# A change to a kernel

A Trainium2 kernel in Tile. Each change is traced through the code before it is run; then its result is given, and at the end why.

## The inputs

From the reference program:

~~~python
D_MODEL = 1024
BATCH = 1
SEQ = 256
DEPTH = 1
RG_WIDTH = D_MODEL
RG_BLOCKS = 8
RG_CONV = 4
RG_C = 8.0
SG_WIDTH = D_MODEL
SG_GROUPS = 8
SG_CHUNK = 128
ATT_HEADS = 8
HEAD_DIM = D_MODEL // ATT_HEADS
ATT_WIDTH = ATT_HEADS * HEAD_DIM
MOBA_BLOCK = 256
MOBA_TOPK = 3
Q_CHUNK = 16
D_FF = 3 * D_MODEL
FFN_CONV = 3
LN_EPS = 1e-5
DEEPNORM_ALPHA = (2 * DEPTH) ** 0.25
DEEPNORM_BETA = (8 * DEPTH) ** -0.25
NEG = -1e30
IN_WIDTHS = (RG_WIDTH, RG_WIDTH, SG_WIDTH, SG_WIDTH, ATT_WIDTH, ATT_WIDTH, ATT_WIDTH,
             D_MODEL, D_MODEL, D_MODEL)
D_IN = sum(IN_WIDTHS)
IN_SPLITS = tuple(sum(IN_WIDTHS[:i]) for i in range(1, len(IN_WIDTHS)))
kernel_name = "hybrid_rglru_gmlp_moba_deepnorm"
_first_inputs = setup_inputs
_narrow_inputs = setup_inputs
~~~

The reference program's inputs, by name, type and shape:

~~~text
x: float32 [1, 256, 1024]
w_in: float32 [1, 1024, 10240]
conv_rg_w: float32 [1, 4, 1024]
conv_rg_b: float32 [1, 1024]
w_rgate: float32 [1, 8, 128, 128]
b_rgate: float32 [1, 1024]
w_igate: float32 [1, 8, 128, 128]
b_igate: float32 [1, 1024]
lru_lambda: float32 [1, 1024]
sgu_ln_g: float32 [1, 1024]
sgu_ln_b: float32 [1, 1024]
w_spatial: float32 [1, 8, 128, 128]
b_spatial: float32 [1, 8, 128]
w_out: float32 [1, 1024, 1024]
ln_mix_g: float32 [1, 1024]
ln_mix_b: float32 [1, 1024]
w_ffn_up: float32 [1, 1024, 6144]
conv_ffn_w: float32 [1, 3, 3072]
conv_ffn_b: float32 [1, 3072]
w_ffn_down: float32 [1, 3072, 1024]
ln_ffn_g: float32 [1, 1024]
ln_ffn_b: float32 [1, 1024]
~~~

## The kernel

This version passes the check below. Parts that the changes do not touch are left out, as marked.

~~~python
from contextlib import ExitStack
import concourse.bass as bass
import concourse.tile as tile
from concourse import mybir
from concourse._compat import with_exitstack
F32 = mybir.dt.float32
F32R = mybir.dt.float32r
AF = mybir.ActivationFunctionType
ALU = mybir.AluOpType
PE = mybir.EngineType.PE
P = 128
D = 1024
S = 256
KT = D // P
H = 8
HD = 128
DFF = 3 * D
ALPHA = 2.0**0.25
EPS = 1e-5
NEG = -1e30
SCALE = HD**-0.5
PACK = [("cw", 32), ("cb", 8), ("br", 8), ("bi", 8), ("lam", 8), ("fw", 72), ("fb", 24)]
PCOL = {}
_at = 0
for _n, _w in PACK:
    PCOL[_n] = _at
    _at += _w
NPACK = _at
LOOK = 3
@with_exitstack
def trunk_kernel(ctx: ExitStack, tc, xT, x, w_in, wrg, wsT, w_out, w_up, w_down, rows, packed, out):
# ... lines 32 to 38 stand in the diff
    tmp = ctx.enter_context(tc.tile_pool(name="tmp", bufs=2))
    small = ctx.enter_context(tc.tile_pool(name="small", bufs=4))
    psa = ctx.enter_context(tc.tile_pool(name="psa", bufs=4, space=bass.MemoryType.PSUM))
    psb = ctx.enter_context(tc.tile_pool(name="psb", bufs=4, space=bass.MemoryType.PSUM))
    def U(name, shape=(P, KT, S), dt=F32):
        return up.tile(list(shape), dt, name=name, tag="U")
    def split(src, hi, lo):
        nc.scalar.copy(hi, src)
        nc.vector.tensor_sub(lo, src, hi.bitcast(F32))
    chunks = []
    def chunk(src):
        chunks.append(src)
# ... lines 51 to 70 stand in the diff
    steps = []
    def step(pe, chunk_ids=(), post=None):
        steps.append((tuple(chunk_ids), pe, post))
    def passes(wh, wl, ah, al):
        return ((wh, ah), (wh, al), (wl, ah))
    par = const.tile([P, NPACK], F32, name="par")
# ... lines 77 to 88 stand in the diff
        nc.gpsimd.memset(ident, 0.0)
        nc.gpsimd.affine_select(out=ident, in_=ident, compare_op=ALU.not_equal, fill=1.0, base=0,
                                pattern=[[-1, P]], channel_multiplier=1)
        nc.gpsimd.memset(mask, 0.0)
        for o in (0, 256):
# ... lines 94 to 99 stand in the diff
        nc.scalar.activation(t[1], t[0], AF.Exp, scale=-1.0)
        nc.vector.tensor_scalar(t[0], t[1], 2.0, None, op0=ALU.add)
        nc.vector.reciprocal(t[2], t[0])
        nc.vector.tensor_mul(t[0], t[1], t[2])
        nc.vector.tensor_mul(t[1], t[0], t[0])
        nc.vector.tensor_scalar(t[2], t[1], 1.0 / 15.0, None, op0=ALU.mult)
        for c in (13, 11, 9, 7, 5, 3):
            nc.vector.scalar_tensor_tensor(t[2], t[2], 1.0 / c, t[1], op0=ALU.add, op1=ALU.mult)
        nc.vector.scalar_tensor_tensor(t[3], t[2], 1.0, t[0], op0=ALU.add, op1=ALU.mult)
        nc.vector.tensor_scalar(t[0], lam, -1.0, 0.0, op0=ALU.mult, op1=ALU.max)
        nc.vector.scalar_tensor_tensor(t[1], t[3], 2.0, t[0], op0=ALU.mult, op1=ALU.add)
        nc.vector.tensor_scalar(sp8, t[1], 8.0, None, op0=ALU.mult)
        nc.vector.tensor_scalar(nsp8, t[1], -8.0, None, op0=ALU.mult)
    def load_row(dst, i):
        nc.sync.dma_start(dst, rows[i : i + 1, :].broadcast_to([P, D]))
    def stats(y, name, n):
        st = small.tile([P, n, 6], F32, name=f"st_{name}", tag="st")
        w = D // n
        return st, (lambda i: nc.vector.bn_stats(st[:, i, :], y[:, i * w : (i + 1) * w]))
    def aggregate(st, name):
        mv = small.tile([P, 2], F32, name=f"mv_{name}", tag="mv")
        ve = small.tile([P, 1], F32, name=f"ve_{name}", tag="ve")
        rs = small.tile([P, 1], F32, name=f"rs_{name}", tag="rs")
        nc.vector.bn_aggr(mv, st)
        nc.vector.tensor_scalar(ve, mv[:, 1:2], EPS, None, op0=ALU.add)
        nc.gpsimd.tensor_tensor(rs, ve, half[:, 0:1], op=ALU.pow)
        return mv, rs
    def normalise(dst, y, mv, rs, g, b):
        nc.vector.scalar_tensor_tensor(dst, y, mv[:, 0:1], g, op0=ALU.subtract, op1=ALU.mult)
        nc.vector.scalar_tensor_tensor(dst, dst, rs, b, op0=ALU.mult, op1=ALU.add)
    def fm_pe(c, dst, cols=slice(0, S), first=False):
        def pe():
            hi, lo = (t.rearrange("p (k m) -> p k m", k=KT) for t in ready[c])
            a_h, a_l = acts
            for j in range(2):
                n = 0
                for w, a in passes(hi, lo, a_h, a_l):
                    for k in range(KT):
                        nc.tensor.matmul(dst[:, j, cols], w[:, k, j * P : (j + 1) * P], a[:, k, cols],
                                         start=(n == 0), stop=(n == 3 * KT - 1))
# ... lines 140 to 158 stand in the diff
        return pool.tile([P, 2, S], F32, name=name, tag="ps")
    def flat(t):
        return t.rearrange("p a b -> p (a b)")
    A_X, A_G, S_U, S_V, Q_, K_, V_, G_A, G_S, G_M = range(10)
    def wi(group, c):
# ... lines 164 to 212 stand in the diff
        nc.scalar.activation(dst, src, AF.Identity, bias=pcol(bname, f), scale=w(taps - 1))
        for d in range(1, taps):
            nc.vector.scalar_tensor_tensor(dst[:, d:], src[:, : S - d], w(taps - 1 - d), dst[:, d:],
                                           op0=ALU.mult, op1=ALU.add)
    xc = {}
    def ax_step(c):
        i = wi(A_X, c)
        def pe():
            cur["p"] = p = bank(f"p_ax{c}")
            fm_pe(i, p)()
        def post():
            p = cur["p"]
            if c == 0:
                xc["f"] = U("xc")
                xc["h"] = U("xch", dt=F32R)
                xc["l"] = U("xcl", dt=F32R)
            for j in range(2):
                conv(xc["f"][:, 2 * c + j, :], p[:, j, :], "cw", "cb", 2 * c + j, 8, 4)
            s = slice(2 * c, 2 * c + 2)
            split(xc["f"][:, s, :], xc["h"][:, s, :], xc["l"][:, s, :])
        step(pe, [i], post)
    gu = {}
    def su_step(c):
        i = wi(S_U, c)
        def pe():
            cur["p"] = p = bank(f"p_su{c}")
            fm_pe(i, p)()
        def post():
            if c == 0:
                gu["f"] = U("gu")
            nc.scalar.activation(gu["f"][:, 2 * c : 2 * c + 2, :], cur["p"], AF.Gelu_apprx_tanh)
        step(pe, [i], post)
    def mix_step(c):
        def pe():
            p = psb.tile([P, 2, 2, P], F32, name=f"p_mix{c}", tag="ps")
            cur["pm"] = p
# ... lines 249 to 258 stand in the diff
            b = ws["b"][:, g].rearrange("p (j t) -> p j t", j=2)
            t = tmp.tile([P, 2, 2, P], F32, name=f"mix{c}", tag="t0")
            for n in range(2):
                nc.vector.tensor_add(t[:, :, n, :], p[:, :, n, :], b)
            ys = gu["f"][:, 2 * c : 2 * c + 2, :]
            nc.vector.tensor_mul(ys, ys, t.rearrange("p j n t -> p j (n t)"))
        step(pe, [], post)
    ga = {}
    def ag_step(c):
        i = wi(A_G, c)
        def pe():
            cur["p"] = p = bank(f"p_ag{c}")
            fm_pe(i, p)()
        def post():
            if c == 0:
                ga["f"] = U("ga")
            nc.scalar.activation(ga["f"][:, 2 * c : 2 * c + 2, :], cur["p"], AF.Gelu_apprx_tanh)
        step(pe, [i], post)
    ri = {}
    def ri_step(g):
        def pe():
            cur["pr"] = p = bank(f"p_ri{g}", psb)
            for m in range(2):
                ops = passes(rg["h"], rg["l"], xc["h"], xc["l"])
                for n, (w, a) in enumerate(ops):
                    nc.tensor.matmul(p[:, m, :], w[:, m, g, :], a[:, g, :], start=(n == 0), stop=(n == 2))
        def post():
            p = cur["pr"]
            if g == 0:
                ri["r"] = U("r")
                ri["i"] = U("i")
            nc.scalar.activation(ri["r"][:, g, :], p[:, 0, :], AF.Sigmoid, bias=pcol("br", g))
            nc.scalar.activation(ri["i"][:, g, :], p[:, 1, :], AF.Sigmoid, bias=pcol("bi", g))
            nc.vector.tensor_mul(ri["i"][:, g, :], ri["i"][:, g, :], xc["f"][:, g, :])
        step(pe, [], post)
    def recur():
        r, ix = ri["r"], ri["i"]
        t = U("th")
        for g in range(KT):
            nc.scalar.activation(t[:, g, :], r[:, g, :], AF.Tanh, scale=sp8[:, g : g + 1])
        for g in range(KT):
            nc.scalar.activation(r[:, g, :], r[:, g, :], AF.Exp, scale=nsp8[:, g : g + 1])
        sq = U("sq")
        for q in range(4):
            s = slice(2 * q, 2 * q + 2)
            nc.vector.tensor_mul(sq[:, s, :], r[:, s, :], r[:, s, :])
            nc.vector.scalar_tensor_tensor(t[:, s, :], sq[:, s, :], 1.0, t[:, s, :], op0=ALU.add, op1=ALU.mult)
        nc.scalar.activation(t, t, AF.Sqrt)
        for g in range(KT):
            nc.vector.tensor_mul(t[:, g, :], t[:, g, :], ix[:, g, :])
            nc.vector.tensor_tensor_scan(sq[:, g, :], r[:, g, :], t[:, g, :], 0.0, op0=ALU.mult, op1=ALU.add)
            nc.vector.tensor_mul(ga["f"][:, g, :], ga["f"][:, g, :], sq[:, g, :])
    sgm = {}
    def gm_step(c):
        i = wi(G_M, c)
        def pe():
            cur["p"] = p = bank(f"p_gm{c}")
            fm_pe(i, p)()
        def post():
            if c == 0:
                sgm["f"] = U("sgm")
            nc.scalar.activation(sgm["f"][:, 2 * c : 2 * c + 2, :], cur["p"], AF.Sigmoid)
        step(pe, [i], post)
    av = {}
    def v_step(c):
# ... lines 324 to 336 stand in the diff
        i = wi(Q_ if which == "q" else K_, c)
        def pe():
            cur["p"] = p = bank(f"p_{which}{c}")
            fm_pe(i, p)()
        def post():
            if which == "q":
                qk[c] = U(f"qk{c}", (P, 4, 2, S), F32R)
# ... lines 344 to 350 stand in the diff
        def pe():
            cur["s"] = []
# ... lines 353 to 362 stand in the diff
            pr = tmp.tile([P, 2, 384], F32, name=f"prob{c}", tag="prob")
            mx = small.tile([P, 2, 2], F32, name=f"mx{c}", tag="mx")
            sm = small.tile([P, 2, 2], F32, name=f"sm{c}", tag="sm")
            parts = ((0, slice(0, P)), (1, slice(P, 384)))
            for j in range(2):
                for t, s in parts:
                    nc.vector.tensor_tensor_reduce(out=pr[:, j, s], in0=cur["s"][j][:, s], in1=mask[:, s], scale=1.0,
                                                   scalar=NEG, op0=ALU.add, op1=ALU.max,
                                                   accum_out=mx[:, j, t : t + 1])
            nc.vector.tensor_scalar(mx, mx, -SCALE, None, op0=ALU.mult)
            for j in range(2):
                for t, s in parts:
                    nc.scalar.activation(pr[:, j, s], pr[:, j, s], AF.Exp, scale=SCALE,
                                         bias=mx[:, j, t : t + 1], accum_out=sm[:, j, t : t + 1])
            nc.vector.reciprocal(sm, sm)
            for j in range(2):
                for t, s in parts:
                    nc.vector.tensor_scalar(pr[:, j, s], pr[:, j, s], sm[:, j, t : t + 1], None, op0=ALU.mult)
            prob[c] = pr
        step(pe, [], post)
    probT = {}
    def trans_step(c):
        def pe():
            cur["t"] = []
            for j in range(2):
                p = psb.tile([P, 384], F32, name=f"p_t{c}{j}", tag="ps")
                cur["t"].append(p)
# ... lines 390 to 412 stand in the diff
        step(pe, [], post)
    mg = {}
    def ga_step(c):
        i = wi(G_A, c)
        def pe():
            cur["p"] = p = bank(f"p_ga{c}")
            fm_pe(i, p)()
        def post():
# ... lines 421 to 428 stand in the diff
        def pe():
            cur["p"] = p = bank(f"p_gs{c}")
            fm_pe(i, p)()
        def post():
            if c == 0:
                mg["h"] = U("mgh", dt=F32R)
                mg["l"] = U("mgl", dt=F32R)
            s = slice(2 * c, 2 * c + 2)
# ... lines 437 to 442 stand in the diff
    res = {}
    def load_mix_rows():
        res["x"] = U("xres", (P, 2, D))
        nc.sync.dma_start(res["x"], x.rearrange("(t p) d -> p t d", p=P))
        res["gb"] = U("gbm", (P, 2, D))
# ... lines 448 to 565 stand in the diff
        sv_step(c)
    post_only(load_ws)
    ax_step(0)
    ax_step(1)
    post_only(load_rg)
    ax_step(2)
    ax_step(3)
    su_step(0)
    su_step(1)
    mix_step(0)
    su_step(2)
    mix_step(1)
    su_step(3)
    mix_step(2)
    ag_step(0)
    mix_step(3)
# ... lines 582 to 587 stand in the diff
        if c < 3:
            gm_step(c + 1)
    v_step(0)
    post_only(recur)
    for c in range(1, 4):
        v_step(c)
# ... lines 594 to 652 stand in the diff
        for c in ids:
            done = max(done, seen.index(c) + 1)
        while at < len(seen) and at < done + LOOK:
            prep(seen[at])
            at += 1
            if at == 1:
                setup()
        pe()
        if post:
            post()
_OUT = (1, 256, 1024)
def kernel(**inputs):
    import numpy as np
    import concourse.bacc as bacc
    from concourse.bass_utils import run_bass_kernel_spmd
    a = {k: np.asarray(v) for k, v in inputs.items()}
    def cont(v):
        return np.ascontiguousarray(v)
    def cols(w):
        n = w.shape[1] // 256
        return cont(w.reshape(KT, P, n, 256).transpose(2, 1, 0, 3)).reshape(n, P, 2048)
    def krows(w):
        n = w.shape[0] // 256
        return cont(w.reshape(n, 2, P, D).transpose(0, 2, 1, 3)).reshape(n, P, 2048)
    def per(v):
# ... lines 678 to 680 left out
    pack = {"cw": a["conv_rg_w"][0], "cb": a["conv_rg_b"], "br": a["b_rgate"], "bi": a["b_igate"],
            "lam": a["lru_lambda"], "fw": a["conv_ffn_w"][0], "fb": a["conv_ffn_b"]}
    arrays = {
        "xT": cont(x.T.reshape(KT, P, S).transpose(1, 0, 2)),
        "x": cont(x),
        "w_in": cols(a["w_in"][0]),
        "wrg": cont(np.stack([a["w_rgate"][0], a["w_igate"][0]]).transpose(2, 0, 1, 3)).reshape(P, 2048),
        "wsT": cont(a["w_spatial"][0].transpose(2, 0, 1)),
        "w_out": krows(a["w_out"][0]),
        "w_up": cols(a["w_ffn_up"][0]),
        "w_down": krows(a["w_ffn_down"][0]),
        "rows": cont(np.stack([a["sgu_ln_g"][0], a["sgu_ln_b"][0], a["b_spatial"][0].reshape(-1),
                               a["ln_mix_g"][0], a["ln_mix_b"][0], a["ln_ffn_g"][0], a["ln_ffn_b"][0]])),
        "packed": cont(np.concatenate([per(pack[n]) for n, _ in PACK], axis=1)),
# ... lines 695 to 698 left out
    for name, v in arrays.items():
        named[f"in_{name}"] = v
        args.append(nc.dram_tensor(f"in_{name}", v.shape, mybir.dt.from_np(v.dtype), kind="ExternalInput").ap())
    args.append(nc.dram_tensor("out_0", (S, D), F32, kind="ExternalOutput").ap())
# ... lines 703 to 706 left out
~~~

## The check

Each version is built for the chip and then run in the instruction-level simulator with its race detector on. The run must end, and the outputs must be finite and agree with the reference within bounds. A version can fail by a data race, a semaphore race, a deadlock, NaN or inf, wrong values, a read of memory that it has not written, or a refusal by the build. The simulator fills memory that was never written with NaN and refuses most reads of bytes that still belong to an earlier tile. Tile gives a tile its slot at its first write; tiles of one tag take their slots in the order in which the code first writes them, while other ready work may be reordered; a deadlock over slots is found when the kernel is built. The race detector takes semaphore waits and drains, with what follows from them, as order. Queue order serves between TensorE's matmuls and transposes, except in the row-tile case below; on another engine it does not order a compute instruction's write after an earlier compute instruction's read, whatever the distance. It also counts as data races, when nothing orders them, two engines on one PSUM bank and 32-partition quadrant, reads included; two matmuls from different row tiles of one tiling mode into one bank and quadrant; and two Pool instructions in which different Q7 cores both read or both write the same 16 partitions, the cores being counted from each operand's start partition. A wait on an engine's compute instruction covers its earlier compute instructions. Most reads of SBUF or PSUM bytes last written under another tensor's name are refused, padding included.

## Change 1, to the kernel above

~~~diff
--- before.py
+++ after.py
@@ -32,7 +32,7 @@
     nc = tc.nc
     ctx.enter_context(tc.manual_schedule(engines={PE}))
     const = ctx.enter_context(tc.tile_pool(name="const", bufs=1))
-    raws = ctx.enter_context(tc.tile_pool(name="raws", bufs=3))
+    raws = ctx.enter_context(tc.tile_pool(name="raws", bufs=5))
     his = ctx.enter_context(tc.tile_pool(name="his", bufs=4))
     los = ctx.enter_context(tc.tile_pool(name="los", bufs=4))
     up = ctx.enter_context(tc.tile_pool(name="up", bufs=10))
@@ -51,20 +51,26 @@
         return len(chunks) - 1
     ready = {}
     def prep(i):
-        raw = raws.tile([P, 2048], F32, name=f"raw{i}", tag="raw")
         hi = his.tile([P, 2048], F32R, name=f"hi{i}", tag="hi")
         lo = los.tile([P, 2048], F32R, name=f"lo{i}", tag="lo")
-        nparts = 4 if i == 0 else 1
-        w = 2048 // nparts
-        for q in range(nparts):
-            s = slice(q * w, (q + 1) * w)
-            nc.sync.dma_start(raw[:, s], chunks[i][:, s])
-            if i == 0:
-                s4 = slice(2 * q, 2 * q + 2)
-                nc.scalar.dma_start(x_raw[:, s4, :], xT[:, s4, :])
-                split(x_raw[:, s4, :], xh[:, s4, :], xl[:, s4, :])
-            split(raw[:, s], hi[:, s], lo[:, s])
         ready[i] = (hi, lo)
+        raw = [raws.tile([P, 1024], F32, name=f"raw{i}{h}", tag="raw") for h in range(2)]
+        if i > 0:
+            for h in range(2):
+                s = slice(1024 * h, 1024 * h + 1024)
+                nc.sync.dma_start(raw[h], chunks[i][:, s])
+                split(raw[h], hi[:, s], lo[:, s])
+            return
+        at = 0
+        for n in (1, 1, 2, 2, 1, 1):
+            s4 = slice(at, at + n)
+            s = slice(at * S, (at + n) * S)
+            r = raw[at // 4][:, at % 4 * S : (at % 4 + n) * S]
+            at += n
+            nc.sync.dma_start(x_raw[:, s4, :], xT[:, s4, :])
+            nc.sync.dma_start(r, chunks[i][:, s])
+            split(x_raw[:, s4, :], xh[:, s4, :], xl[:, s4, :])
+            split(r, hi[:, s], lo[:, s])
     x_raw = U("x_raw")
     xh = const.tile([P, KT, S], F32R, name="xh")
     xl = const.tile([P, KT, S], F32R, name="xl")
@@ -77,12 +83,18 @@
     ident = const.tile([P, P], F32, name="ident")
     mask = const.tile([P, 384], F32, name="mask")
     half = const.tile([P, 2], F32, name="half")
-    z8 = const.tile([P, 8], F32, name="z8")
+    idle = const.tile([P, P], mybir.dt.bfloat16, name="idle")
     sp8 = const.tile([P, 8], F32, name="sp8")
     nsp8 = const.tile([P, 8], F32, name="nsp8")
     def pcol(name, i, n=1):
         c = PCOL[name] + i
         return par[:, c : c + n]
+    def start():
+        nc.vector.memset(idle, 0.0)
+        nc.scalar.activation(half, idle[:, :2], AF.Gelu_apprx_tanh)
+        p = psb.tile([P, 512], F32, name="p_idle", tag="ps")
+        for _ in range(32):
+            nc.tensor.matmul(p[:, :P], idle, idle, start=True, stop=True)
     def setup():
         nc.sync.dma_start(par, packed)
         nc.gpsimd.memset(half, -0.5)
@@ -94,6 +106,7 @@
             nc.gpsimd.affine_select(out=mask[:, o : o + P], in_=mask[:, o : o + P],
                                     compare_op=ALU.is_ge, fill=NEG, base=0,
                                     pattern=[[-1, P]], channel_multiplier=1)
+    def softplus():
         lam = pcol("lam", 0, 8)
         t = [small.tile([P, 8], F32, name=f"sp{k}", tag=f"sp{k}", bufs=1) for k in range(4)]
         nc.vector.scalar_tensor_tensor(t[0], lam, -1.0, lam, op0=ALU.mult, op1=ALU.max)
@@ -140,19 +153,16 @@
                         n += 1
         acts = cur["acts"]
         return pe
+    def tm_mm(c, dst, tok, ks, acts):
+        hi, lo = (t.rearrange("p (k m) -> p k m", k=KT) for t in ready[c])
+        for m, (w, a) in enumerate(passes(hi, lo, *acts)):
+            for k in ks:
+                nc.tensor.matmul(dst, a[:, k, tok * P : (tok + 1) * P], w[:, k, :],
+                                 start=(ks[0] == 0 and m == 0 and k == 0),
+                                 stop=(ks[-1] == KT - 1 and m == 2 and k == KT - 1))
     def tm_pe(c, dst):
-        def pe():
-            hi, lo = (t.rearrange("p (k m) -> p k m", k=KT) for t in ready[c])
-            ps = passes(hi, lo, xh, xl)
-            if c == 0:
-                order = [(w, a, k) for k2 in range(0, KT, 2) for w, a in ps for k in (k2, k2 + 1)]
-            else:
-                order = [(w, a, k) for w, a in ps for k in range(KT)]
-            for tok in range(2):
-                for n, (w, a, k) in enumerate(order):
-                    nc.tensor.matmul(dst[:, tok, :], a[:, k, tok * P : (tok + 1) * P], w[:, k, :],
-                                     start=(n == 0), stop=(n == len(order) - 1))
-        return pe
+        for tok in range(2):
+            tm_mm(c, dst[:, tok, :], tok, range(KT), (xh, xl))
     cur = {"acts": (xh, xl)}
     def bank(name, pool=None):
         pool = pool or psa
@@ -164,49 +174,49 @@
         return chunk(w_in[group * 4 + c])
     va = U("va", (P, 2, D))
     vst = small.tile([P, 2, 4, 6], F32, name="vst", tag="vst", bufs=1)
-    vn = {}
     def sv_step(c):
         i = wi(S_V, c)
         def pe():
-            cur["p"] = p = bank(f"p_sv{c}")
-            tm_pe(i, p)()
-        def post():
-            p = cur["p"]
+            if c > 0:
+                p = bank(f"p_sv{c}")
+                cur["p"] = [p[:, 0, :], p[:, 1, :]]
+                tm_pe(i, p)
+                return
+            cur["p"] = [bank(f"p_sv0{tok}")[:, 0, :] for tok in range(2)]
+            for k in range(KT):
+                for tok in range(2):
+                    tm_mm(i, cur["p"][tok], tok, range(k, k + 1), (xh, xl))
+        def post():
             cols = slice(c * S, (c + 1) * S)
-            nc.scalar.activation(va[:, :, cols], p, AF.Gelu_apprx_tanh)
             for tok in range(2):
+                nc.scalar.activation(va[:, tok, cols], cur["p"][tok], AF.Gelu_apprx_tanh)
                 nc.vector.bn_stats(vst[:, tok, c, :], va[:, tok, cols])
             if c == 3:
                 gb = U("gb", (P, 2, D))
                 load_row(gb[:, 0, :], 0)
                 load_row(gb[:, 1, :], 1)
-                vh = U("vh", (P, 2, D), F32R)
-                vl = U("vl", (P, 2, D), F32R)
                 for tok in range(2):
                     mv, rs = aggregate(vst[:, tok], f"sv{tok}")
                     normalise(va[:, tok, :], va[:, tok, :], mv, rs, gb[:, 0, :], gb[:, 1, :])
-                    split(va[:, tok, :], vh[:, tok, :], vl[:, tok, :])
-                vn["h"], vn["l"] = vh, vl
         step(pe, [i], post)
     ws = {}
     def load_ws():
-        raw = raws.tile([P, KT, P], F32, name="ws_raw", tag="raw")
+        raw = U("ws_raw", (P, KT, P))
         nc.sync.dma_start(raw, wsT)
         nc.gpsimd.affine_select(out=raw, in_=raw, compare_op=ALU.is_ge, fill=0.0, base=0,
                                 pattern=[[0, KT], [1, P]], channel_multiplier=-1)
-        wt = U("wt", (P, 2, KT, P), F32R)
-        split(raw, wt[:, 0], wt[:, 1])
-        ws["h"], ws["l"] = wt[:, 0], wt[:, 1]
+        ws["f"] = raw
         bs = U("bs", (P, D))
         load_row(bs, 2)
         ws["b"] = bs
     rg = {}
     def load_rg():
-        raw = raws.tile([P, 2048], F32, name="rg_raw", tag="raw")
-        nc.sync.dma_start(raw, wrg)
         hi = U("rg_hi", (P, 2, KT, P), F32R)
         lo = U("rg_lo", (P, 2, KT, P), F32R)
-        split(raw, hi.rearrange("p a g j -> p (a g j)"), lo.rearrange("p a g j -> p (a g j)"))
+        for m in range(2):
+            raw = raws.tile([P, KT, P], F32, name=f"rg_raw{m}", tag="raw")
+            nc.sync.dma_start(raw.rearrange("p g j -> p (g j)"), wrg[:, m * D : (m + 1) * D])
+            split(raw, hi[:, m], lo[:, m])
         rg["h"], rg["l"] = hi, lo
     def conv(dst, src, wname, bname, f, stride, taps):
         w = lambda k: pcol(wname, k * stride + f)
@@ -249,10 +259,8 @@
             for j in range(2):
                 g = 2 * c + j
                 for n in range(2):
-                    ops = passes(ws["h"], ws["l"], vn["h"], vn["l"])
-                    for m, (w, v) in enumerate(ops):
-                        nc.tensor.matmul(p[:, j, n, :], v[:, n, g * P : (g + 1) * P], w[:, g, :],
-                                         start=(m == 0), stop=(m == 2))
+                    nc.tensor.matmul(p[:, j, n, :], va[:, n, g * P : (g + 1) * P], ws["f"][:, g, :],
+                                     start=True, stop=True)
         def post():
             p = cur["pm"]
             g = slice(2 * c * P, (2 * c + 2) * P)
@@ -324,13 +332,15 @@
         i = wi(V_, c)
         def pe():
             cur["p"] = p = bank(f"p_v{c}")
-            tm_pe(i, p)()
+            tm_pe(i, p)
         def post():
             if c == 0:
                 av["h"] = U("avh", (P, 2, D), F32R)
                 av["l"] = U("avl", (P, 2, D), F32R)
+                av["r"] = U("avr", (P, D))
             s = slice(c * S, (c + 1) * S)
             split(cur["p"], av["h"][:, :, s], av["l"][:, :, s])
+            nc.scalar.copy(av["r"][:, s], cur["p"][:, 1, :])
         step(pe, [i], post)
     qk = {}
     def qk_step(which, c):
@@ -344,7 +354,9 @@
             o = 0 if which == "q" else 2
             hl = (qk[c][:, o], qk[c][:, o + 1])
             split(cur["p"], *hl)
-            qk[which, c] = hl
+            first = tmp.tile([P, 2, P], F32, name=f"{which}f{c}", tag=f"{which}f")
+            nc.scalar.copy(first, cur["p"][:, :, :P])
+            qk[which, c] = (*hl, first)
         step(pe, [i], post)
     prob = {}
     def score_step(c):
@@ -353,10 +365,9 @@
             for j in range(2):
                 p = psb.tile([P, 384], F32, name=f"p_s{c}{j}", tag="ps")
                 cur["s"].append(p)
-                (qh, ql), (kh, kl) = qk["q", c], qk["k", c]
+                (qh, ql, qf), (kh, kl, kf) = qk["q", c], qk["k", c]
+                nc.tensor.matmul(p[:, :P], qf[:, j, :], kf[:, j, :], start=True, stop=True)
                 ops = passes(kh, kl, qh, ql)
-                for m, (k, q) in enumerate(ops):
-                    nc.tensor.matmul(p[:, :P], q[:, j, :P], k[:, j, :P], start=(m == 0), stop=(m == 2))
                 for m, (k, q) in enumerate(ops):
                     nc.tensor.matmul(p[:, P:], q[:, j, P:], k[:, j, :], start=(m == 0), stop=(m == 2))
         def post():
@@ -390,23 +401,22 @@
                 for b in range(3):
                     nc.tensor.transpose(p[:, b * P : (b + 1) * P], prob[c][:, j, b * P : (b + 1) * P], ident)
         def post():
-            pT = U(f"pT{c}", (P, 2, 2, 384), F32R)
-            hl = (pT[:, 0], pT[:, 1])
-            for j in range(2):
-                split(cur["t"][j], hl[0][:, j, :], hl[1][:, j, :])
-            probT[c] = hl
+            pT = U(f"pT{c}", (P, 2, 2, S), F32R)
+            last = tmp.tile([P, 2, P], F32, name=f"pTl{c}", tag="pTl", bufs=1)
+            for j in range(2):
+                split(cur["t"][j][:, :S], pT[:, 0, j, :], pT[:, 1, j, :])
+                nc.scalar.copy(last[:, j, :], cur["t"][j][:, S:])
+            probT[c] = (pT[:, 0], pT[:, 1], last)
         step(pe, [], post)
-    om = {}
     def pv_step(c):
         def pe():
             cur["o"] = p = bank(f"p_o{c}", psb)
             for j in range(2):
                 s = slice((2 * c + j) * HD, (2 * c + j + 1) * HD)
-                ops = passes(av["h"], av["l"], *probT[c])
-                for m, (v, t) in enumerate(ops):
-                    nc.tensor.matmul(p[:, j, :], v[:, 0, s], t[:, j, : 2 * P], start=(m == 0), stop=False)
-                for m, (v, t) in enumerate(ops):
-                    nc.tensor.matmul(p[:, j, P:], v[:, 1, s], t[:, j, 2 * P :], start=False, stop=(m == 2))
+                th, tl, last = probT[c]
+                for m, (v, t) in enumerate(passes(av["h"], av["l"], th, tl)):
+                    nc.tensor.matmul(p[:, j, :], v[:, 0, s], t[:, j, :], start=(m == 0), stop=False)
+                nc.tensor.matmul(p[:, j, P:], av["r"][:, s], last[:, j, :], start=False, stop=True)
         def post():
             s = slice(2 * c, 2 * c + 2)
             nc.vector.tensor_mul(sgm["f"][:, s, :], cur["o"], sgm["f"][:, s, :])
@@ -421,8 +431,7 @@
             s = slice(2 * c, 2 * c + 2)
             t = tmp.tile([P, 2, S], F32, name=f"sga{c}", tag="t0")
             nc.scalar.activation(t, cur["p"], AF.Sigmoid)
-            nc.vector.tensor_mul(t, t, ga["f"][:, s, :])
-            nc.vector.tensor_add(sgm["f"][:, s, :], sgm["f"][:, s, :], t)
+            nc.vector.tensor_mul(ga["f"][:, s, :], ga["f"][:, s, :], t)
         step(pe, [i], post)
     def gs_step(c):
         i = wi(G_S, c)
@@ -437,6 +446,7 @@
             t = tmp.tile([P, 2, S], F32, name=f"sgs{c}", tag="t0")
             nc.scalar.activation(t, cur["p"], AF.Sigmoid)
             nc.vector.tensor_mul(t, t, gu["f"][:, s, :])
+            nc.vector.tensor_add(t, t, ga["f"][:, s, :])
             nc.vector.tensor_add(t, t, sgm["f"][:, s, :])
             split(t, mg["h"][:, s, :], mg["l"][:, s, :])
         step(pe, [i], post)
@@ -448,118 +458,217 @@
         load_row(res["gb"][:, 0, :], 3)
         load_row(res["gb"][:, 1, :], 4)
     wo = [None] * 4
-    def wo_step(tok, c):
+    HALVES = (slice(0, 512), slice(512, D))
+    QUARTERS = tuple(slice(q * S, (q + 1) * S) for q in range(4))
+    def row_mm(dst, parts, tok, s, start=False, stop=False):
+        n = 0
+        for c, acts, k0 in parts:
+            hi, lo = (t.rearrange("p (k m) -> p k m", k=2) for t in ready[c])
+            for k in range(2):
+                for w, a in passes(hi, lo, *acts):
+                    nc.tensor.matmul(dst, a[:, k0 + k, tok * P : (tok + 1) * P], w[:, k, s],
+                                     start=(start and n == 0), stop=(stop and n == 6 * len(parts) - 1))
+                    n += 1
+    def wo_mm(dst, cs, tok, s, **kw):
+        row_mm(dst, [(wo[c], (mg["h"], mg["l"]), 2 * c) for c in cs], tok, s, **kw)
+    def wo_start(tok):
+        res["po", tok] = [psb.tile([P, 512], F32, name=f"p_wo{tok}{h}", tag="ps") for h in range(2)]
+    def wo0_step(c):
+        wo[c] = chunk(w_out[c])
         def pe():
             if c == 0:
-                res["po", tok] = [psb.tile([P, 512], F32, name=f"p_wo{tok}{h}", tag="ps") for h in range(2)]
-            hi, lo = (t.rearrange("p (k m) -> p k m", k=2) for t in ready[wo[c]])
-            for k in range(2):
-                f = 2 * c + k
-                for h in range(2):
-                    for m, (w, a) in enumerate(passes(hi, lo, mg["h"], mg["l"])):
-                        nc.tensor.matmul(res["po", tok][h], a[:, f, tok * P : (tok + 1) * P],
-                                         w[:, k, h * 512 : (h + 1) * 512],
-                                         start=(f == 0 and m == 0), stop=(f == KT - 1 and m == 2))
+                wo_start(0)
+            for h in range(2):
+                wo_mm(res["po", 0][h], [c], 0, HALVES[h], start=(c == 0), stop=(c == 3))
         def post():
             if c < 3:
                 return
-            if tok == 0:
-                res["x1"] = U("x1", (P, 2, D))
-                res["hl"] = [U(f"x1T{x}", dt=F32R) for x in "hl"]
-            y = res["x1"][:, tok, :]
-            st, put = stats(y, f"m{tok}", 2)
+            res["x1"] = U("x1", (P, 2, D))
+            res["hl"] = [U(f"x1T{x}", dt=F32R) for x in "hl"]
+            y = res["x1"][:, 0, :]
+            st, put = stats(y, "m0", 2)
             for h in range(2):
                 s = slice(h * 512, (h + 1) * 512)
-                nc.vector.scalar_tensor_tensor(y[:, s], res["x"][:, tok, s], ALPHA, res["po", tok][h],
+                nc.vector.scalar_tensor_tensor(y[:, s], res["x"][:, 0, s], ALPHA, res["po", 0][h],
                                                op0=ALU.mult, op1=ALU.add)
                 put(h)
-            mv, rs = aggregate(st, f"m{tok}")
+            mv, rs = aggregate(st, "m0")
             normalise(y, y, mv, rs, res["gb"][:, 0, :], res["gb"][:, 1, :])
-        if tok == 0:
-            wo[c] = chunk(w_out[c])
         step(pe, [wo[c]], post)
-    def x1t_step(tok):
-        pool = psa if tok == 0 else psb
-        def pe():
-            res["pt"] = []
-            for q in range(2):
-                p = pool.tile([P, 4, P], F32, name=f"p_x1t{tok}{q}", tag="ps")
-                res["pt"].append(p)
-                for k in range(4):
-                    f = 4 * q + k
-                    nc.tensor.transpose(p[:, k, :], res["x1"][:, tok, f * P : (f + 1) * P], ident)
-        def post():
-            for q in range(2):
-                s = slice(4 * q, 4 * q + 4)
-                t = slice(tok * P, (tok + 1) * P)
-                split(res["pt"][q], res["hl"][0][:, s, t], res["hl"][1][:, s, t])
+    def x1t_pe(tok, q, pool):
+        res["pt", tok, q] = p = pool.tile([P, 2, P], F32, name=f"p_x1t{tok}{q}", tag="ps")
+        for k in range(2):
+            f = 2 * q + k
+            nc.tensor.transpose(p[:, k, :], res["x1"][:, tok, f * P : (f + 1) * P], ident)
+    def x1t_post(tok, q):
+        s = slice(2 * q, 2 * q + 2)
+        t = slice(tok * P, (tok + 1) * P)
+        split(res["pt", tok, q], res["hl"][0][:, s, t], res["hl"][1][:, s, t])
+    def add_residual(y, x, p, s):
+        nc.vector.scalar_tensor_tensor(y[:, s], x[:, s], ALPHA, p, op0=ALU.mult, op1=ALU.add)
+    def wo1_step(part):
+        def pe():
+            if part == 0:
+                wo_start(1)
+                for h in range(2):
+                    wo_mm(res["po", 1][h], (0, 1), 1, HALVES[h], start=True, stop=(h == 1))
+            elif part == 1:
+                wo_mm(res["po", 1][0], (2, 3), 1, HALVES[0], stop=True)
+            else:
+                for q in (2, 3):
+                    res["pq", q] = psb.tile([P, S], F32, name=f"p_woq{q}", tag="ps")
+                    wo_mm(res["pq", q], (2, 3), 1, QUARTERS[q], start=True, stop=True)
+        def post():
+            y = res["x1"][:, 1, :]
+            xr = res["x"][:, 1, :]
+            if part == 0:
+                res["st1"] = stats(y, "m1", 4)
+                add_residual(y, xr, res["po", 1][1], HALVES[1])
+                return
+            st, put = res["st1"]
+            if part == 1:
+                add_residual(y, xr, res["po", 1][0], HALVES[0])
+                put(0)
+                put(1)
+                return
+            for q in (2, 3):
+                s = QUARTERS[q]
+                nc.vector.tensor_add(y[:, s], y[:, s], res["pq", q])
+                put(q)
+            mv, rs = aggregate(st, "m1")
+            for s in QUARTERS:
+                normalise(y[:, s], y[:, s], mv, rs, res["gb"][:, 0, s], res["gb"][:, 1, s])
+        step(pe, [wo[c] for c in ((0, 1), (2, 3), (2, 3))[part]], post)
+    def x1t0_step():
+        def pe():
+            for q in range(4):
+                x1t_pe(0, q, psa)
+        def post():
+            for q in range(4):
+                x1t_post(0, q)
         step(pe, [], post)
     pf = {}
     cid = {}
-    def up_step(which, c, cols=slice(0, S)):
-        if (which, c) not in cid:
-            cid[which, c] = chunk(w_up[c if which == "g" else 12 + c])
-        i = cid[which, c]
-        def pe():
-            if (which, c) not in pf:
-                pf[which, c] = bank(f"p_{which}{c}")
+    def up_chunk(which, c):
+        return chunk(w_up[c if which == "g" else 12 + c])
+    def gate_post(c):
+        t = tmp.tile([P, 2, S], F32, name=f"cv{c}", tag="t0")
+        for j in range(2):
+            conv(t[:, j, :], pf["g", c][:, j, :], "fw", "fb", 2 * c + j, 24, 3)
+        nc.scalar.activation(t, t, AF.Gelu_apprx_tanh)
+        pf["t", c] = t
+    def up_step(which, c):
+        i = up_chunk(which, c)
+        def pe():
+            pf[which, c] = bank(f"p_{which}{c}")
             cur["acts"] = res["hl"]
-            fm_pe(i, pf[which, c], cols)()
-        def post():
-            if cols.stop < S:
+            fm_pe(i, pf[which, c])()
+        def post():
+            if which == "g":
+                gate_post(c)
                 return
-            if which == "g":
-                t = tmp.tile([P, 2, S], F32, name=f"cv{c}", tag="t0")
-                for j in range(2):
-                    conv(t[:, j, :], pf["g", c][:, j, :], "fw", "fb", 2 * c + j, 24, 3)
-                nc.scalar.activation(t, t, AF.Gelu_apprx_tanh)
-                pf["t", c] = t
-            else:
-                t = pf["t", c]
-                nc.vector.tensor_mul(t, t, pf["u", c])
-                hl = [tmp.tile([P, 2, S], F32R, name=f"act{x}{c}", tag=f"act{x}") for x in "hl"]
-                split(t, *hl)
-                pf["a", c] = hl
-        step(pe, [i], post)
+            t = pf["t", c]
+            nc.vector.tensor_mul(t, t, pf["u", c])
+            hl = [tmp.tile([P, 2, S], F32R, name=f"act{x}{c}", tag=f"act{x}") for x in "hl"]
+            split(t, *hl)
+            pf["a", c] = hl
+        step(pe, [i], post)
+    def first_gates():
+        ids = [up_chunk("g", c) for c in range(2)]
+        pairs = [(2 * q, 2 * q + 1) for q in range(4)]
+        def mm(c, tok, ks):
+            tm_mm(ids[c], pf["tm", c][:, tok, :], tok, ks, res["hl"])
+        def open_pe():
+            for c in range(2):
+                pf["tm", c] = bank(f"p_tg{c}")
+            mm(0, 0, range(KT))
+        step(open_pe, ids)
+        for q in range(4):
+            def pe(q=q):
+                mm(1, 0, pairs[q])
+                x1t_pe(1, q, psb)
+            step(pe, ids, lambda q=q: x1t_post(1, q))
+        def evacuate(c):
+            t = tmp.tile([P, 2, 384], F32, name=f"tg{c}", tag="prob")[:, :, :S]
+            nc.scalar.copy(t, pf["tm", c])
+            pf["tg", c] = t
+        step(lambda: [mm(0, 1, ks) for ks in pairs], ids, lambda: evacuate(0))
+        step(lambda: [mm(1, 1, ks) for ks in pairs], ids, lambda: evacuate(1))
+    def gate_trans(c):
+        def pe():
+            pf["g", c] = p = bank(f"p_g{c}")
+            for j in range(2):
+                for tok in range(2):
+                    nc.tensor.transpose(p[:, j, tok * P : (tok + 1) * P], pf["tg", c][:, tok, j * P : (j + 1) * P], ident)
+        step(pe, [], lambda: gate_post(c))
     NFC = DFF // 256
-    def down_step(c, toks=(0, 1)):
-        if ("d", c) not in cid:
-            cid["d", c] = chunk(w_down[c])
-        i = cid["d", c]
+    def down_mm(dst, cs, tok, s, **kw):
+        row_mm(dst, [(cid[c], pf["a", c], 0) for c in cs], tok, s, **kw)
+    def down_step(c):
+        cid[c] = i = chunk(w_down[c])
         def pe():
             if c == 0:
                 for tok in range(2):
                     res["pd", tok] = [psb.tile([P, 512], F32, name=f"p_d{tok}{h}", tag="ps") for h in range(2)]
-            hi, lo = (t.rearrange("p (k m) -> p k m", k=2) for t in ready[i])
-            for tok in toks:
-                for k in range(2):
-                    for h in range(2):
-                        for m, (w, a) in enumerate(passes(hi, lo, *pf["a", c])):
-                            nc.tensor.matmul(res["pd", tok][h], a[:, k, tok * P : (tok + 1) * P],
-                                             w[:, k, h * 512 : (h + 1) * 512],
-                                             start=(c == 0 and k == 0 and m == 0),
-                                             stop=(c == NFC - 1 and k == 1 and m == 2))
-        def post():
-            if c == 0 and 0 in toks:
+            for tok in range(2):
+                for h in range(2):
+                    down_mm(res["pd", tok][h], [c], tok, HALVES[h], start=(c == 0),
+                            stop=(c == NFC - 3 and tok == 1 and h == 1))
+        def post():
+            if c == 0:
                 res["gb2"] = U("gbf", (P, 2, D))
                 load_row(res["gb2"][:, 0, :], 5)
                 load_row(res["gb2"][:, 1, :], 6)
-            if c < NFC - 1:
+            if c == NFC - 3:
+                y = res["x1"][:, 1, :]
+                pf["st", 1] = stats(y, "f1", 4)
+                add_residual(y, y, res["pd", 1][1], HALVES[1])
+        step(pe, [i], post)
+    def finish(tok):
+        y = res["x1"][:, tok, :]
+        g, b = (res["gb2"][:, n, :] for n in range(2))
+        mv, rs = aggregate(pf["st", tok][0], f"f{tok}")
+        for s in HALVES:
+            nc.vector.scalar_tensor_tensor(y[:, s], y[:, s], mv[:, 0:1], g[:, s], op0=ALU.subtract, op1=ALU.mult)
+        for s in (HALVES[0], *QUARTERS[2:]):
+            nc.vector.scalar_tensor_tensor(y[:, s], y[:, s], rs, b[:, s], op0=ALU.mult, op1=ALU.add)
+            nc.sync.dma_start(out[tok * P : (tok + 1) * P, s], y[:, s])
+    def last_step(part):
+        last = (NFC - 2, NFC - 1)
+        if part == 0:
+            for c in last:
+                cid[c] = chunk(w_down[c])
+        def pe():
+            if part == 0:
+                for h in range(2):
+                    down_mm(res["pd", 0][h], last, 0, HALVES[h], stop=True)
+            elif part == 1:
+                down_mm(res["pd", 1][0], last, 1, HALVES[0], stop=True)
+            else:
+                res["pq"] = p = psa.tile([P, S], F32, name=f"p_dq{part}", tag="ps")
+                down_mm(p, last, 1, QUARTERS[part], start=True, stop=True)
+        def post():
+            y = res["x1"][:, int(part > 0), :]
+            if part == 0:
+                pf["st", 0] = stats(y, "f0", 4)
+                for h in range(2):
+                    add_residual(y, y, res["pd", 0][h], HALVES[h])
+                for q in range(4):
+                    pf["st", 0][1](q)
+                finish(0)
                 return
-            for tok in toks:
-                y = res["x1"][:, tok, :]
-                st, put = stats(y, f"f{tok}", 2)
-                for h in range(2):
-                    s = slice(h * 512, (h + 1) * 512)
-                    nc.vector.scalar_tensor_tensor(y[:, s], y[:, s], ALPHA, res["pd", tok][h],
-                                                   op0=ALU.mult, op1=ALU.add)
-                    put(h)
-                mv, rs = aggregate(st, f"f{tok}")
-                for h in range(2):
-                    s = slice(h * 512, (h + 1) * 512)
-                    normalise(y[:, s], y[:, s], mv, rs, res["gb2"][:, 0, s], res["gb2"][:, 1, s])
-                    nc.sync.dma_start(out[tok * P : (tok + 1) * P, s], y[:, s])
-        step(pe, [i], post)
+            put = pf["st", 1][1]
+            if part == 1:
+                add_residual(y, y, res["pd", 1][0], HALVES[0])
+                put(0)
+                put(1)
+                return
+            s = QUARTERS[part]
+            nc.vector.tensor_add(y[:, s], y[:, s], res["pq"])
+            put(part)
+            if part == 3:
+                finish(1)
+        step(pe, [cid[c] for c in last], post)
     def post_only(f):
         step(lambda: None, [], f)
     for c in range(4):
@@ -582,6 +691,7 @@
     for c in range(1, 4):
         ag_step(c)
     gm_step(0)
+    post_only(softplus)
     for c in range(4):
         ri_step(2 * c)
         ri_step(2 * c + 1)
@@ -594,59 +704,54 @@
     qk_step("q", 0)
     qk_step("k", 0)
     qk_step("q", 1)
+    qk_step("k", 1)
     score_step(0)
-    qk_step("k", 1)
     qk_step("q", 2)
+    qk_step("k", 2)
     score_step(1)
     trans_step(0)
-    qk_step("k", 2)
     qk_step("q", 3)
+    qk_step("k", 3)
+    pv_step(0)
     score_step(2)
-    pv_step(0)
     trans_step(1)
-    qk_step("k", 3)
     post_only(load_mix_rows)
     ga_step(0)
+    ga_step(1)
+    pv_step(1)
     score_step(3)
-    pv_step(1)
     trans_step(2)
-    ga_step(1)
+    ga_step(2)
+    ga_step(3)
     pv_step(2)
-    ga_step(2)
     trans_step(3)
-    ga_step(3)
+    gs_step(0)
     pv_step(3)
-    for c in range(4):
+    for c in range(1, 4):
         gs_step(c)
     for c in range(4):
-        wo_step(0, c)
-    for c in range(3):
-        wo_step(1, c)
-    x1t_step(0)
-    wo_step(1, 3)
-    first = slice(0, P)
-    rest = slice(P, S)
-    up_step("g", 0, first)
-    up_step("u", 0, first)
-    up_step("g", 1, first)
-    x1t_step(1)
-    up_step("g", 0, rest)
-    up_step("u", 0, rest)
-    up_step("g", 1, rest)
+        wo0_step(c)
+    wo1_step(0)
+    wo1_step(1)
+    x1t0_step()
+    wo1_step(2)
+    first_gates()
+    gate_trans(0)
+    up_step("u", 0)
+    gate_trans(1)
     up_step("u", 1)
     for c in range(2, NFC):
         up_step("g", c)
         down_step(c - 2)
         up_step("u", c)
-    down_step(NFC - 2, (0,))
-    down_step(NFC - 1, (0,))
-    down_step(NFC - 2, (1,))
-    down_step(NFC - 1, (1,))
+    for part in range(4):
+        last_step(part)
     uses = [c for ids, _, _ in steps for c in ids]
     seen = []
     for c in uses:
         if c not in seen:
             seen.append(c)
+    start()
     at = 0
     done = 0
     for n, (ids, pe, post) in enumerate(steps):
~~~

### Trace

1. Hunks in order.
 - `raws` goes to 5 slots, each now [P,1024] (4 KiB).
 - `prep` uses two half-raws per chunk; chunk 0 loads in pieces 1,1,2,2,1,1.
 - `z8` goes, and bf16 `idle` and `start()` come in.
 - The softplus part of `setup` becomes `softplus`.
 - `tm_mm` replaces the body of `tm_pe`; `sv_step(0)` uses two PSUM banks.
 - `vh/vl/wt` go, so mix uses fp32 `va` and `ws["f"]`. `load_rg` runs in halves.
 - New fp32 copies: `av["r"]` (tag U), `qf`/`kf`, `pTl` (tmp).
 - The gate sum moves: `ga` is multiplied in place and added in `gs_step`.
 - The w_out, up and down steps are rewritten: `row_mm`, `wo1_step`, `first_gates`, `gate_trans`, `last_step`.
 - The step order changes.

2. `prep(0)`: `at` runs 0,1,2,4,6,7 and the sizes sum to 8. At `at`=2, n=2, `raw[0][:, 512:1024]` matches chunk columns 512:1024. At 4, `raw[1][:, 0:512]` matches 1024:1536. No piece straddles a raw tile. `xh`, `xl`, `hi` and `lo` are fully written. For i>0 each half is loaded whole and then split into `hi[:, s]`.

3. `start()`: `idle` is memset before both readers. ACT writes `half` from it, then `setup` does `nc.gpsimd.memset(half, -0.5)`. Could the order flip? It is a write after write on one tile, which Tile tracks, and the `pow` reads come later. `p_idle` is one psb bank that nothing reads. No printed line uses `z8`. `softplus` reads `par`, loaded in setup, and writes `sp8`/`nsp8` before `recur` reads them.

4. Written bits. `sv_step(0)` keeps tok 0 and tok 1 open together, but in `p_sv00` and `p_sv01`, separate banks. Start is true only for k=0,m=0; stop only for k=7,m=2. In `tm_pe` both toks share a bank, one group after the other. The Trainium skill's PSUM page says a first matmul clears bits, not data, over its bank and quadrants, so a finished group survives. `first_gates`: `mm(0,0,all)` finishes before `mm(0,1,...)` starts in `p_tg0`; `mm(1,0)` finishes over four pairs before `mm(1,1)`. In `pv_step` the j group opens over 256 columns, and the last fp32 matmul adds into columns 128:256 with their bits set; j=1 opens after j=0 is done. These hold.

5. w_out tok 1: `po[1][0]` takes chunks 0,1 in part 0, then 2,3 in part 1 with stop. `po[1][1]` takes 0,1 only, and quarters 2,3 get chunks 2,3 through `pq`, added to y. All four chunks count once. FFN: `pd[1][1]` closes at c=9 and is added with ALPHA; parts 2,3 add chunks 10,11. `pd[1][0]` closes in part 1, and `pd[0]` in part 0. `put` covers 0..3 before each aggregate of m1, f0 and f1. Outputs cover 0:512, 512:768, 768:1024.

6. Gates: `p_tg` is [token, 256 features]; `gate_trans` puts feature block j and token block tok at `p[:, j, tok*P:...]`, the layout `conv` reads. The tg tiles borrow tag `prob` at its own shape, and only the written `[:, :, :S]` is read.

7. Weight slots: 4 in `his`, LOOK=3. Can a prepared chunk need a slot held by a later step? At `wo0_step(1)`, g0 is prepared and needs wo0's slot, freed only by `wo1_step(0)`. The matmuls up to there need wo0..wo3, all four resident, and nothing from g0; the split just waits. wo2, wo3 free after part 2, before u0 is needed. In `first_gates`, g0,g1,u0,u1 fill four slots and g2 waits for `mm(0,1)`. d10 and d11 are resident together; so are `act10` and `act11` in 2 slots, act9 having been used before u11.

8. U has 10 slots; live counts:
 - At ag0: va, ws_raw, bs, xc, xch, xcl, rg_hi, rg_lo, gu, ga = 10.
 - At ri0: gu, ga, sgm, xc, xch, xcl, rg×2, r, i = 10.
 - `recur` after v0: gu, ga, sgm, r, i, avh, avl, avr, th, sq = 10.
 - After trans1 with xres and gbm: gu, ga, sgm, av×3, qk3, pT1, xres, gbm = 10.
 - At gs0: gu, ga, sgm, av×3, xres, gbm, pT3 = 9, then mgh = 10, and mgl would be the 11th.

9. Does mgl deadlock? Its first write is the vector subtract of gs0's post. It needs pT3 or an av tile released, which `pv_step(3)` does. pv3 reads pT3 and `pTl3`, written by trans3's post, plus `av`, and takes a psb bank whose earlier readers are older posts. None needs mgl, and no U tile is first written between. On PE, gs0's matmuls precede pv3 and need only a psa bank and weights. Vector work is not held to program order; only PE is manual. The subtract waits and then runs. No cycle.

10. Smaller tags: qf/kf (2): qf2 needs score0 done and qf3 needs score1; both precede. `pTl` (1): pv0 precedes trans1, pv1 precedes trans2, pv2 precedes trans3. prob (2): trans0 precedes score2, trans1 precedes score3. psb: scores, transposes and pv are evacuated by their own posts; po×2, po×2, pq×2, x1t×4, pd×4 rotate the same way.

11. Gate sum: gs0 runs before pv3 but reads sgm slice 0:2, final since pv0, and ga slice 0:2 from ga0. gs3 follows pv3.

12. Space, bytes per partition:
 - up 81920, his+los 65536, raws 20480: 167936.
 - const: xh, xl 16384, par 640, ident 512, mask 1536, idle 256, three of 32: 19424.
 - tmp: t0 4096, prob 6144, act 8192, qf/kf 4096, pTl 1024: 23552.
 - small: st 384, mv/ve/rs 384, mx/sm 256, sp 128, vst 192: 1344.
 
 Total 212256 against about 212,800, so about 550 bytes remain. It fits, narrowly.

13. Legality: fp32 by fp32 and F32R by F32R pairs are kept in each matmul but the bf16 ones of `start()`; no GpSimd operand is in PSUM; each output stays in one bank.

14. Forecast: no fault found. The riskiest new access is mgl's first write as an eleventh U tile, closed by pv3 depending on nothing after it; the margin of about 550 bytes comes next. A pass is expected.

Verdict before the run: it passes the check (chance of passing: 83 in 100).

### Result

The version passed the check.

## Why change 1 passed

A near version was refused by the build:

~~~text
ValueError: I-5380: Engine Pool is invalid for TensorScalarPtr instruction. Must be DVE. A scalar_tensor_tensor runs only on the Vector engine (DVE), and the compiler refuses the program. Use nc.vector.scalar_tensor_tensor
  line 786, in kernel: trunk_kernel(tc, *args)
  line 744, in trunk_kernel: post()
  line 646, in post: finish(tok)
  line 624, in finish: nc.gpsimd.scalar_tensor_tensor(y[:, hi], y[:, hi], mv[:, 0:1], g[:, hi], op0=ALU.subtract, op1=ALU.mult)
~~~

From that version to this one (the hunks that bear on the fault; 4 others are left out):

~~~diff
--- before.py
+++ after.py
@@ -403,5 +403,5 @@
         def post():
             pT = U(f"pT{c}", (P, 2, 2, S), F32R)
-            last = tmp.tile([P, 2, P], F32, name=f"pTl{c}", tag="pTl")
+            last = tmp.tile([P, 2, P], F32, name=f"pTl{c}", tag="pTl", bufs=1)
             for j in range(2):
                 split(cur["t"][j][:, :S], pT[:, 0, j, :], pT[:, 1, j, :])
@@ -459,14 +459,17 @@
         load_row(res["gb"][:, 1, :], 4)
     wo = [None] * 4
-    def wo_mm(tok, c, q=None):
-        hi, lo = (t.rearrange("p (k m) -> p k m", k=2) for t in ready[wo[c]])
-        for k in range(2):
-            f = 2 * c + k
-            for h in range(2) if q is None else [q // 2]:
-                w0, w1 = (0, 512) if q is None else (q % 2 * S, q % 2 * S + S)
-                for m, (w, a) in enumerate(passes(hi, lo, mg["h"], mg["l"])):
-                    nc.tensor.matmul(res["po", tok][h][:, w0:w1], a[:, f, tok * P : (tok + 1) * P],
-                                     w[:, k, h * 512 + w0 : h * 512 + w1],
-                                     start=(f == 0 and m == 0), stop=(f == KT - 1 and m == 2))
+    HALVES = (slice(0, 512), slice(512, D))
+    QUARTERS = tuple(slice(q * S, (q + 1) * S) for q in range(4))
+    def row_mm(dst, parts, tok, s, start=False, stop=False):
+        n = 0
+        for c, acts, k0 in parts:
+            hi, lo = (t.rearrange("p (k m) -> p k m", k=2) for t in ready[c])
+            for k in range(2):
+                for w, a in passes(hi, lo, *acts):
+                    nc.tensor.matmul(dst, a[:, k0 + k, tok * P : (tok + 1) * P], w[:, k, s],
+                                     start=(start and n == 0), stop=(stop and n == 6 * len(parts) - 1))
+                    n += 1
+    def wo_mm(dst, cs, tok, s, **kw):
+        row_mm(dst, [(wo[c], (mg["h"], mg["l"]), 2 * c) for c in cs], tok, s, **kw)
     def wo_start(tok):
         res["po", tok] = [psb.tile([P, 512], F32, name=f"p_wo{tok}{h}", tag="ps") for h in range(2)]
@@ -501,30 +505,37 @@
         t = slice(tok * P, (tok + 1) * P)
         split(res["pt", tok, q], res["hl"][0][:, s, t], res["hl"][1][:, s, t])
+    def add_residual(y, x, p, s):
+        nc.vector.scalar_tensor_tensor(y[:, s], x[:, s], ALPHA, p, op0=ALU.mult, op1=ALU.add)
     def wo1_step(part):
         def pe():
             if part == 0:
                 wo_start(1)
-                wo_mm(1, 0)
-                wo_mm(1, 1)
+                for h in range(2):
+                    wo_mm(res["po", 1][h], (0, 1), 1, HALVES[h], start=True, stop=(h == 1))
             elif part == 1:
-                for c in (2, 3):
-                    wo_mm(1, c, 0)
+                wo_mm(res["po", 1][0], (2, 3), 1, HALVES[0], stop=True)
             else:
-                for q in range(1, 4):
-                    for c in (2, 3):
-                        wo_mm(1, c, q)
-        def post():
-            if part < 2:
+                for q in (2, 3):
+                    res["pq", q] = psb.tile([P, S], F32, name=f"p_woq{q}", tag="ps")
+                    wo_mm(res["pq", q], (2, 3), 1, QUARTERS[q], start=True, stop=True)
+        def post():
+            y = res["x1"][:, 1, :]
+            xr = res["x"][:, 1, :]
+            if part == 0:
+                res["st1"] = stats(y, "m1", 4)
+                add_residual(y, xr, res["po", 1][1], HALVES[1])
                 return
-            y = res["x1"][:, 1, :]
-            st, put = stats(y, "m1", 4)
-            qs = [slice(q * S, (q + 1) * S) for q in range(4)]
-            for q, s in enumerate(qs):
-                nc.vector.scalar_tensor_tensor(y[:, s], res["x"][:, 1, s], ALPHA,
-                                               res["po", 1][q // 2][:, q % 2 * S : q % 2 * S + S],
-                                               op0=ALU.mult, op1=ALU.add)
+            st, put = res["st1"]
+            if part == 1:
+                add_residual(y, xr, res["po", 1][0], HALVES[0])
+                put(0)
+                put(1)
+                return
+            for q in (2, 3):
+                s = QUARTERS[q]
+                nc.vector.tensor_add(y[:, s], y[:, s], res["pq", q])
                 put(q)
             mv, rs = aggregate(st, "m1")
-            for s in qs:
+            for s in QUARTERS:
                 normalise(y[:, s], y[:, s], mv, rs, res["gb"][:, 0, s], res["gb"][:, 1, s])
         step(pe, [wo[c] for c in ((0, 1), (2, 3), (2, 3))[part]], post)
@@ -721,7 +745,6 @@
         down_step(c - 2)
         up_step("u", c)
-    last_step(0)
-    for q in range(4):
-        last_step(1, q)
+    for part in range(4):
+        last_step(part)
     uses = [c for ids, _, _ in steps for c in ids]
     seen = []
~~~

The near version was refused because `finish` issued `nc.gpsimd.scalar_tensor_tensor(y[:, hi], ...)`. The message gives the rule: a scalar_tensor_tensor "runs only on the Vector engine (DVE)". In this version both halves go through `for s in HALVES:` with `nc.vector.scalar_tensor_tensor`, so the instruction is legal.

The new accumulation is the other risk. Under the Trainium skill's PSUM page, a first matmul clears the bits of its bank and quadrants, so two groups in one bank and quadrant that both begin with such a matmul must not be open together. `sv_step(0)` opens two groups at once but gives each its own tile, `p_sv0{tok}`. The late quarters get fresh banks, `p_woq{q}` and `p_dq{part}`, and are added to `y` with `tensor_add`, while `add_residual` has already taken the bank holding the earlier chunks. Every chunk is counted once.

The tightest slot is tag U: with xres, gbm, gu, ga, sgm, three av tiles, pT3 and mgh live at `gs_step(0)`, mgl is an eleventh tile. `pv_step(3)` releases pT3 and the av tiles and needs no mgl, so the wait ends. `bufs=1` on `pTl` also keeps a second 1024-byte buffer out of `tmp`; with the trace's sums the spare is about 550 bytes, so the doubled tile would likely not fit.

On a chip. No chip run of this version is shown, and a pass in the simulator leaves that open.

The trace in hindsight. The forecast was right; steps 5, 8 and 9 carry most of it. Of GpSimd, step 13 says only that none of its operands is in PSUM; it does not name the engine rule on which the near version fell, though its verdict holds, since `finish` uses `nc.vector`.

Step 7 holds: counted from wo0, done is 2 at `wo0_step(1)`, so `done + LOOK` lets preparation reach index 4, which is g0, and g0 needs wo0's slot. After it, g1 takes wo1's slot, free after part 0, and u0 takes wo2's, free after part 2.

The pass settles the doubts over U slots and space.

To carry over. When work is moved to balance engines, check that the engine may run that exact instruction; when an accumulation is cut into pieces, check that pieces open together that each begin with a clearing first matmul do not share a PSUM bank and quadrant, and that every chunk is added once.
